# A change to a kernel

A Trainium2 kernel in Tile. Each change is traced through the code before it is run; then its result is given, and at the end why.

## The inputs

From the reference program:

~~~python
D_MODEL = 1024
BATCH = 1
SEQ = 2048
DEPTH = 1
HEAD_DIM = 64
MIX_WIDTH = D_MODEL
N_MIXERS = 4
HEADS_PER_MIXER = MIX_WIDTH // (N_MIXERS * HEAD_DIM)
GROUP_WIDTH = HEADS_PER_MIXER * HEAD_DIM
N_HEADS_TOTAL = N_MIXERS * HEADS_PER_MIXER
QUERY_BLOCK = 128
NUM_BUCKETS = 32
REL_MAX_DIST = 2048
DILATED_CONFIGS = ((128, 1), (512, 4), (2048, 16))
SWA_WINDOW = 128
SWA_KV_HEADS = HEADS_PER_MIXER // 2
DIFF_QK_DIM = HEAD_DIM // 2
CMP_LEN = 32
CMP_STRIDE = 16
CMP_HIDDEN = 256
SLC_BLOCK = 64
SLC_TOPK = 16
NSA_WINDOW = 512
NSA_BRANCHES = 3
RMS_EPS = 1e-6
NEG_INF = -1e30
FORCE_SELECT = 1e9
TINY = 1e-30
PROJ_SIZES = (
    GROUP_WIDTH, GROUP_WIDTH, GROUP_WIDTH,
    GROUP_WIDTH, SWA_KV_HEADS * HEAD_DIM, SWA_KV_HEADS * HEAD_DIM,
    GROUP_WIDTH, GROUP_WIDTH, GROUP_WIDTH,
    GROUP_WIDTH, HEAD_DIM, HEAD_DIM, HEAD_DIM, HEAD_DIM, HEAD_DIM, HEAD_DIM,
    HEADS_PER_MIXER * NSA_BRANCHES,
    MIX_WIDTH,
)
PROJ_WIDTH = sum(PROJ_SIZES)
def setup_inputs(seed: int = 0) -> dict:
    key = jax.random.key(seed)
    ks = jax.random.split(key, 15)
    nrm = lambda k, shape, sc: sc * jax.random.normal(k, shape, jnp.float32)
    return {
        'x': nrm(ks[0], (BATCH, SEQ, D_MODEL), 1.0),
        'rel_bias_table': nrm(ks[1], (NUM_BUCKETS, N_HEADS_TOTAL), 0.5),
        'norm_w': 1.0 + nrm(ks[2], (DEPTH, D_MODEL), 0.02),
        'w_in': nrm(ks[3], (DEPTH, D_MODEL, PROJ_WIDTH), D_MODEL ** -0.5),
        'w_out': nrm(ks[4], (DEPTH, MIX_WIDTH, D_MODEL), MIX_WIDTH ** -0.5),
        'qk_gain': 1.0 + nrm(ks[5], (DEPTH, 8, HEAD_DIM), 0.02),
        'qk_gain_diff': 1.0 + nrm(ks[6], (DEPTH, 2, DIFF_QK_DIM), 0.02),
        'attn_sinks': nrm(ks[7], (DEPTH, HEADS_PER_MIXER), 1.0),
        'diff_lambda': nrm(ks[8], (DEPTH, 4, DIFF_QK_DIM), 0.1),
        'diff_subln': 1.0 + nrm(ks[9], (DEPTH, HEAD_DIM), 0.02),
        'cmp_pos': nrm(ks[10], (DEPTH, 2, CMP_LEN, HEAD_DIM), 0.02),
        'cmp_w1': nrm(ks[11], (DEPTH, 2, CMP_LEN * HEAD_DIM, CMP_HIDDEN), (CMP_LEN * HEAD_DIM) ** -0.5),
        'cmp_b1': nrm(ks[12], (DEPTH, 2, CMP_HIDDEN), 0.02),
        'cmp_w2': nrm(ks[13], (DEPTH, 2, CMP_HIDDEN, HEAD_DIM), CMP_HIDDEN ** -0.5),
        'cmp_b2': nrm(ks[14], (DEPTH, 2, HEAD_DIM), 0.02),
    }
def setup_inputs(seed=0):
    import zlib
    import numpy as np
    out = dict(_drawn_inputs(seed))
    spreads = {}
    factors = {'norm_w': 5.385,
     'qk_gain': 8.0,
     'qk_gain_diff': 8.0,
     'attn_sinks': 8.0,
     'diff_lambda': 4.771,
     'diff_subln': 8.0,
     'cmp_pos': 8.0,
     'cmp_b1': 8.0,
     'cmp_b2': 8.0}
    for name, (base, spread) in spreads.items():
        noise = np.random.default_rng([zlib.crc32(name.encode()), seed]).standard_normal(out[name].shape)
        drawn = base * np.exp(spread * noise) if base else spread * noise
        out[name] = __import__('jax').numpy.asarray(drawn.astype(out[name].dtype))
    for name, factor in factors.items():
        out[name] = (out[name] * factor).astype(out[name].dtype)
    return out
~~~

## The kernel

This version passes the check below. Parts that the changes do not touch are left out, as marked.

~~~python
import math
from contextlib import ExitStack
import numpy as np
import concourse.bass as bass
import concourse.tile as tile
from concourse import mybir
from concourse._compat import with_exitstack
from concourse.masks import make_identity
F32 = mybir.dt.float32
F32R = mybir.dt.float32r
BF16 = mybir.dt.bfloat16
AF = mybir.ActivationFunctionType
OP = mybir.AluOpType
AX = mybir.AxisListType
S = 2048
D = 1024
NT = S // 128
KT = D // 128
EPS = 1e-6
NEG = -1e30
BIG = 1e9
LOW = -3.0e38
FMIN = 1.1754943508222875e-38
# ... lines 24 to 49 left out
    parts = [(d, d >= 0)]
# ... lines 51 to 61 left out
    at = 0
# ... lines 63 to 71 left out
    blk = np.zeros((128, S), np.float32)
# ... lines 73 to 79 left out
    add = np.where(forced, BIG, np.where(j > cur, NEG, 0.0)).astype(np.float32)
    sel = np.stack([mul.reshape(NT, 128, 32), add.reshape(NT, 128, 32)], 2)
    sel = np.ascontiguousarray(sel[8:].transpose(1, 0, 2, 3))
    return _onehot(), blk, sel
def rev(t, hi, n):
    stop = hi - n
    return t[:, hi:(stop if stop >= 0 else None):-1]
@with_exitstack
def tile_hybrid_heads(ctx, tc, a):
    nc = tc.nc
    PE, V, A, G = nc.tensor, nc.vector, nc.scalar, nc.gpsimd
    sy = nc.sync
    ctx.enter_context(tc.manual_schedule())
    const = ctx.enter_context(tc.tile_pool(name="const", bufs=1))
    dram = ctx.enter_context(tc.tile_pool(name="dram", bufs=1, space=bass.MemoryType.DRAM))
    ps_j = ctx.enter_context(tc.tile_pool(name="ps_j", bufs=2, space=bass.MemoryType.PSUM))
    ps_s = ctx.enter_context(tc.tile_pool(name="ps_s", bufs=2, space=bass.MemoryType.PSUM))
    ps_t = ctx.enter_context(tc.tile_pool(name="ps_t", bufs=3, space=bass.MemoryType.PSUM))
    ps_o = ctx.enter_context(tc.tile_pool(name="ps_o", bufs=1, space=bass.MemoryType.PSUM))
    T = dict(PE=0.0, ACT=0.0, DVE=0.0, POOL=0.0, SP=0.0, DMA=0.0)
    ring = {"s": [0.0] * 2, "pt": [0.0] * 3, "j": [0.0] * 2, "o": [0.0]}
    nxt = dict.fromkeys(ring, 0)
    waiting = []
    urgent = []
    fillers = []
    INF = 1e18
    LATE = 3000.0
    def op(eng, ns, after=0.0):
        T[eng] = max(T[eng], after) + ns
        return T[eng] + 120.0
    def mm(n):
        return max(107.0, 0.4167 * n)
    def av(n, ap=0):
        return 0.833 * n + 75.0 + 93.0 * ap
    def vv(n):
        return 1.042 * n + 68.0
    def mv(dst, src, after=0.0):
        sy.dma_start(dst, src)
        T["SP"] = max(T["SP"], T["PE"], after) + 475.0
        T["DMA"] = max(T["DMA"], T["SP"] + 650.0) + 4.0 * math.prod(dst.shape) / 360.0
        return T["DMA"] + 1900.0
    class Later:
        def __init__(self, ready, f):
            self.ready, self.f = ready, f
        def run(self):
            if self.f is not None:
                f, self.f = self.f, None
                f()
    def defer(ready, f):
        h = Later(ready, f)
        waiting.append(h)
        return h
    def urg():
        return max(urgent[0][0], at("pt"), free("th", 2) if urgent[0][2] else 0.0)
    def soon():
        return min([h.ready for h in waiting if h.f is not None] + [urg() for u in urgent[:1]] + [INF])
# ... lines 136 to 150 left out
    def at(tag):
        return ring[tag][nxt[tag]]
    def take(tag):
        while at(tag) == INF:
            force()
        k = nxt[tag]
        nxt[tag] = (k + 1) % len(ring[tag])
        ring[tag][k] = INF
        return tag, k
    def give(slot, t):
        ring[slot[0]][slot[1]] = t
    def force():
        h = min((h for h in waiting if h.f is not None), key=lambda h: h.ready, default=None)
# ... lines 164 to 186 left out
        return all(have(g, p) for p in range(4))
    SPLITS = {"C": 4, "A": 4, "B": 3, "D": 5}
    side, more = [], []
    queues = (more, side, fillers)
    def step_need(q):
        while q:
            f = q[0]
            if f[2] is None:
                fill_next(q)
                continue
            return f[2]() if callable(f[2]) else f[2]
        return INF
# ... lines 199 to 209 left out
    def start(name, gen, q=None):
        (fillers if q is None else q).append([name, gen, None])
    def until(cond):
        poll()
        while not cond():
            need = fill_need()
            if need <= T["PE"]:
                fill_step()
            else:
                T["PE"] = max(T["PE"], min(need, soon()))
            poll()
    def drain():
        poll()
        while waiting or urgent:
            until = soon()
            while T["PE"] < until and fill_need() <= T["PE"]:
                fill_step()
            T["PE"] = max(T["PE"], min(until, fill_need()))
            poll()
    def drive(units, nbuf=3, depth=2):
        us, steps = [], []
# ... lines 231 to 296 left out
        slot = take("pt")
        ps = ps_t.tile([128, 512], F32, name="pt")
# ... lines 299 to 329 left out
    def unit(pool, s1, banks, n, ready, close):
        return dict(pool=pool, s1=s1, banks=banks, n=n, ready=ready, close=close, split={}, pready={})
    def o_turn(ot, n, dst, wt=None):
        slot = take("pt")
        ps = ps_t.tile([128, 512], F32, name="pt")
        for i in range(n):
            PE.transpose(ps[:, i * 128:(i + 1) * 128], ot[:, i * 128:(i + 1) * 128], ident)
        e = op("PE", 107.0 * n) + 60.0
        p3 = ps[:, :n * 128].rearrange("p (t c) -> p t c", c=128)
        A.activation(dst, p3[:, :, 0:64], AF.Copy)
        e = op("ACT", av(n * 64), e)
        V.tensor_tensor(dst, dst, p3[:, :, 64:128], op=OP.add)
        e = op("DVE", vv(n * 64), e)
        give(slot, e)
        if wt is not None:
            G.tensor_tensor(dst, dst, wt.unsqueeze(2).broadcast_to([128, n, 64]), op=OP.mult)
            e = op("POOL", 147.0 + 1.67 * n * 64, e)
        return e
    def bc_row(src, n):
        return bass.AP(tensor=src.tensor, offset=src.offset, ap=[[0, 128], [1, n]])
    ident = const.tile([128, 128], F32, name="ident")
# ... lines 351 to 364 left out
    TT = {(g, j): dram.tile([256, S], F32, name="t%s%d" % (g, j))
          for g in "CDAB" for j in range(len(GROUPS[g])) if GROUPS[g][j] is not None}
    TC = [dram.tile([128, 16, 128], F32, name="tc%d" % i) for i in range(2)]
    VV = {g: dram.tile([S, VAT[g][1] * 128], F32, name="vv" + g) for g in "CDAB"}
# ... lines 369 to 371 left out
    yp_d = dram.tile([S, 256], F32, name="yp_d")
# ... lines 373 to 378 left out
    def hankel(dst, head, seg, width, c0=0):
        v = fvec[head:head + 1, SEG[seg] + c0:SEG[seg] + c0 + 1]
        return mv(dst, bass.AP(tensor=v.tensor, offset=v.offset, ap=[[1, 128], [1, width]]))
# ... lines 382 to 392 left out
        V.tensor_scalar(subln, subln, 0.8, None, op0=OP.mult)
# ... lines 394 to 428 left out
    px = ctx.enter_context(tc.tile_pool(name="px", bufs=2))
    progress = {}
    GORDER = "CDAB"
    X, xt_ready = {}, {}
# ... lines 433 to 436 left out
        xt = px.tile([128, 512], F32, name="xt")
        X[n, c] = (xt, mv(xt, a["xt"][n % NT][:, c * 512:(c + 1) * 512], xt_ready.get((n - 1, c), 0.0)))
    def x_split(n, c):
        xt, e = X[n, c]
        h = px.tile([128, 512], F32R, name="xh", bufs=3)
        l = px.tile([128, 512], F32R, name="xl", bufs=3)
        G.tensor_scalar(h, xt, 1.0, 0.0, op0=OP.mult, op1=OP.add)
# ... lines 444 to 450 left out
        X[n, c] = (h, l)
# ... lines 452 to 460 left out
    def weights(g, first=None):
        w = len(COLS[g])
        CH = ((0, 512), (512, w))
        depth = 16 if first else 4
# ... lines 465 to 467 left out
        def load(i, after=0.0):
            hf, k = divmod(i, KT)
            lo, hi = CH[hf]
            if first:
                rw = first.tile([128, 512], F32, name="raw0", bufs=16)
            else:
                rw = px.tile([128, 512], F32, name="raw", bufs=4)
            e = mv(rw[:, :hi - lo], a["w_" + g][k][:, lo:hi], after)
            if (hf, k) in locked:
                parked[hf, k] = (e, lambda: split(i, rw, e))
            else:
                defer(e, lambda: split(i, rw, e))
# ... lines 480 to 493 left out
    def project(g, first=None):
# ... lines 495 to 502 left out
        after = GORDER[GORDER.index(g) + 1:][:1]
        def row_scale(t):
            xr = first.tile([128, D], F32, name="xr", bufs=2)
            r = mv(xr, a["x"][t * 128:(t + 1) * 128, :])
            def go():
                sq = first.tile([128, D], F32, name="sqx", bufs=1)
# ... lines 509 to 518 left out
        def evac_qk(t, ps, e, st, keep):
# ... lines 520 to 523 left out
            sq = px.tile([128, 512], F32, name="sq", bufs=1)
# ... lines 525 to 530 left out
            def two():
                V.tensor_reduce(ss[:, :nh], sq[:, :nn].rearrange("p (h d) -> p h d", d=dh), AX.X, OP.add)
                e2 = op("DVE", vv(nn), e)
# ... lines 534 to 553 left out
        def values(t, ps, lo, e, then):
# ... lines 555 to 561 left out
            def low():
                V.scalar_tensor_tensor(vs[:, :nv, 64:128], vp, r1, vs[:, :nv, 0:64], op0=OP.mult, op1=OP.subtract)
                e2 = op("DVE", vv(nv * 64), e)
# ... lines 565 to 570 left out
        def gates(t, ps, e):
# ... lines 572 to 577 left out
            ng = g1 - g0
# ... lines 579 to 585 left out
        def turn(t3, j, gi, keep):
            s4 = slice((t3 - 3) * 128, (t3 + 1) * 128)
            slot = take("pt")
            ps = ps_t.tile([128, 512], F32, name="pt")
# ... lines 590 to 595 left out
            def split(src, dst, gc, e):
# ... lines 597 to 601 left out
                def low():
                    V.scalar_tensor_tensor(tl, src, gc, th, op0=OP.mult, op1=OP.subtract)
                    e2 = op("DVE", vv(512), e)
# ... lines 605 to 614 left out
            def version(v, e):
                hd = alloc("sq", 1)
                xs = px.tile([128, 512], F32, name="sq", bufs=1)
# ... lines 618 to 622 left out
                def go():
                    p = t3 // 4
                    e2 = mv(TC[v][:, :, p * 32:(p + 1) * 32], xs.rearrange("p (l c) -> p l c", l=16))
# ... lines 626 to 714 left out
    def load_k(th, tl, g, j, r0):
        for i, t_ in enumerate((th, tl)):
            for half in range(2):
                e = mv(raw(t_)[half * 64:half * 64 + 64], TT[g, j][i * 128 + r0:i * 128 + r0 + 64, :])
        return e
    def load_q(tq, src, r0, c0, n):
        for i in range(2):
            e = mv(raw(tq)[i * 64:i * 64 + 64], src[i * 128 + r0:i * 128 + r0 + 64, c0:c0 + n])
        return e
    def load_v(dst, g, col):
        return mv(raw(dst), dv(VV[g])[:, :, col * 128:(col + 1) * 128])
    def row_steps(pool, tag, bufs, q, kst, H, t, need, done, mask=None, free=None):
        nk = (t + 1) * 128
        st = {}
        steps = []
        def chunk(ci, k0):
            if ci == 0:
# ... lines 732 to 734 left out
                st["mx"] = pool.tile([128, 4], F32, name="mx", bufs=5)
# ... lines 736 to 750 left out
                V.tensor_reduce(nm, st["mx"][:, :ci + 1], AX.X, OP.max, negate=True)
# ... lines 752 to 767 left out
    def group_c():
      with tc.tile_pool(name="cs", bufs=1) as cs, tc.tile_pool(name="cw", bufs=2) as cw:
        H = cs.tile([128, S], F32, name="H")
        VS = {}
        Km = [cs.tile([128, S], F32R, name="K%d" % m) for m in range(2)]
        Qc, qready = {}, {}
        tm = {("k", p): 0.0 for p in range(4)}
        tm["v"] = 0.0
        def q_load(h, t0):
            j, r0 = h // 2, (h % 2) * 64
            for m in range(2):
                qq = cw.tile([128, 256], F32R, name="Q%d" % m)
                for c in range(4):
                    e = mv(raw(qq)[c * 32:(c + 1) * 32],
                                 TT["C", j][(c // 2) * 128 + r0 + m * 32:(c // 2) * 128 + r0 + m * 32 + 32,
                                            t0 * 128:t0 * 128 + 256])
                Qc[h, t0, m] = qq
            qready[h, t0] = e
# ... lines 786 to 799 left out
            vs = cs.tile([128, 4, 128], F32R, name="VS", bufs=6)
# ... lines 801 to 803 left out
        def make(h, t0):
            rows, part = {}, {}
            rt = {}
            den = cw.tile([128, 2, 2], F32, name="den", bufs=4)
# ... lines 808 to 854 left out
            for i in range(2):
                t = t0 + i
                s1 += row_steps(cw, "pa", 4, q(0, t), [Km[0]], H, t, need, done(i, 0))
                s1 += row_steps(cw, "pb", 1, q(1, t), [Km[1]], H, t, need, done(i, 1), free=pbfree)
            def ready(bi):
                if 0 not in rt or 1 not in rt:
                    return None
                return max(rt[0], rt[1], tm["v"])
            def close(ot):
                O = cw.tile([128, 2, 64], F32, name="O")
                rd = cw.tile([128, 4], F32, name="rd")
                V.reciprocal(rd[:, 0:2], den[:, :, 0])
                e = o_turn(ot, 2, O, rd[:, 0:2])
                sq = cw.tile([128, 64], F32, name="sqo", bufs=1)
                ss = rd[:, 2:4]
                def rest():
                    for i in range(2):
                        A.activation(sq, O[:, i], AF.Square, accum_out=ss[:, i:i + 1])
                    e2 = op("ACT", 2 * av(64, 1), e)
                    G.tensor_scalar(ss, ss, 1.0 / 64, EPS, op0=OP.mult, op1=OP.add)
                    G.tensor_tensor(ss, ss, expo[:, :2], op=OP.pow)
                    G.tensor_tensor(O, O, ss.unsqueeze(2).broadcast_to([128, 2, 64]), op=OP.mult)
                    G.tensor_tensor(O, O, subln.unsqueeze(1).broadcast_to([128, 2, 64]), op=OP.mult)
                    e3 = op("POOL", 1400.0, e2)
                    last.append(defer(e3 + LATE, lambda: mv(dv(y_d["C"])[:, t0:t0 + 2, h * 64:h * 64 + 64], O)))
                while last:
                    last.pop(0).run()
                last.append(defer(e, rest))
            return unit(cw, s1, causal_banks(rows, t0, lambda b: VS[h, b // 4][:, b % 4, :]), 2, ready, close)
        last, pbfree = [], [0.0]
        drive([(lambda h=h, t0=t0: make(h, t0)) for h in range(4) for t0 in range(0, 16, 2)])
        drain()
    KCH = const.tile([128, 128], F32R, name="KCH")
# ... lines 888 to 921 stand in the diff
            po = ps_j.tile([128, 512], F32, name="j")
            for c in range(8):
                rw, e = raws[c]
                yield max(e, tready[c // 2])
                for i in range(2):
# ... lines 927 to 932 stand in the diff
            V.tensor_tensor(h2, hx, hx, op=OP.mult)
            V.tensor_scalar(h2, h2, 0.044715, 1.0, op0=OP.mult, op1=OP.add)
            V.tensor_tensor(h2, h2, hx, op=OP.mult)
            e = op("DVE", 1500.0, e)
            give(slot, e)
            A.activation(h2, h2, AF.Tanh, scale=GELU_C)
            e = op("ACT", av(256), e)
            yield e
            V.scalar_tensor_tensor(h2, h2, 1.0, hx, op0=OP.add, op1=OP.mult)
            V.tensor_scalar(h2, h2, 0.5, None, op0=OP.mult)
            e = op("DVE", 600.0, e)
            st = {}
            def turn_h():
                slot = take("pt")
                ps = ps_t.tile([128, 512], F32, name="pt")
                for i in range(2):
                    PE.transpose(ps[:, i * 128:(i + 1) * 128], h2[:, i * 128:(i + 1) * 128], ident)
                e = op("PE", 214.0) + 60.0
                V.tensor_copy(hT, ps[:, :256])
                st["e"] = op("DVE", vv(256), e)
                give(slot, st["e"])
            urgent.append((e, turn_h, False))
            yield lambda st=st: max(st.get("e", INF), at("j"))
            slot = take("j")
            po2 = ps_j.tile([128, 512], F32, name="j")
            for i in range(2):
                PE.matmul(po2[:, 0:64], lhsT=hT[:, i * 128:(i + 1) * 128], rhs=w2[:, i * 64:(i + 1) * 64],
                          start=(i == 0), stop=(i == 1))
            e = op("PE", 428.0) + 60.0
            V.tensor_tensor(tok[ti], po2[:, 0:64], b2, op=OP.add)
# ... lines 963 to 965 left out
        A.activation(sq, kc, AF.Square, accum_out=ss)
        e = op("ACT", av(64, 1), e)
        G.tensor_scalar(ss, ss, 1.0 / 64, EPS, op0=OP.mult, op1=OP.add)
        G.tensor_tensor(ss, ss, expo[:, 0:1], op=OP.pow)
        e = op("POOL", 500.0, e)
        yield e
        for i in range(2):
            V.tensor_scalar(kd[:, i * 64:(i + 1) * 64], kc, ss, None, op0=OP.mult)
        e = op("DVE", 280.0, e)
        st = {}
        def turn_k():
            slot = take("pt")
            ps = ps_t.tile([128, 512], F32, name="pt")
            PE.transpose(ps[:, 0:128], kd, ident)
            e = op("PE", 107.0) + 60.0
            A.activation(KCH, ps[:, 0:128], AF.Copy, scale=gcol(8))
            e = op("ACT", av(128, 1), e)
            V.scalar_tensor_tensor(KCL, ps[:, 0:128], gcol(8), KCH, op0=OP.mult, op1=OP.subtract)
            st["e"] = op("DVE", vv(128), e)
            give(slot, st["e"])
        urgent.append((e, turn_k, False))
        yield lambda: st.get("e", INF)
        A.activation(VC[:, 0:64], vc, AF.Copy)
        e = op("ACT", av(64))
        V.tensor_tensor(VC[:, 64:128], vc, VC[:, 0:64], op=OP.subtract)
        op("DVE", vv(64), e)
    def group_d():
      with tc.tile_pool(name="dk", bufs=1) as dk:
        sg = dk.tile([128, 16, 12], F32, name="sg")
        mv(sg, dv(dg_d))
# ... lines 996 to 1015 stand in the diff
                    for i in range(8):
# ... lines 1017 to 1135 stand in the diff
                    if c == 0:
                        st[h] = dw.tile([128, 640], F32, name="pw%d" % h)
                    P = st[h]
                    k1 = c * 512
                    m = min(512, n - k1)
                    slot = take("s")
                    ps = ps_s.tile([128, 512], F32, name="s")
                    for i, kk in enumerate((KWH, KWL)):
                        PE.matmul(ps[:, :m], lhsT=qt(h, t), rhs=kk[:, b0 * 128 + k1:b0 * 128 + k1 + m],
                                  start=(i == 0), stop=(i == 1))
                    e = op("PE", 2 * mm(m)) + 60.0
                    V.tensor_tensor_reduce(P[:, k1:k1 + m], ps[:, :m], rev(HW[h], (t - b0) * 128 + 127 - k1, m),
                                           1.0, LOW, OP.add, OP.max, st["mx"][:, h, c:c + 1])
                    e = op("DVE", vv(m), e)
                    give(slot, e)
                    if c == nch - 1:
                        nm = st["nm"][:, h:h + 1]
                        V.tensor_reduce(nm, st["mx"][:, h, :nch], AX.X, OP.max, negate=True)
                        e = op("DVE", 130.0, e)
                        def weights():
                            A.activation(P[:, :n], P[:, :n], AF.Exp, bias=nm, accum_out=st["den"][:, h:h + 1])
                            st["e"] = op("ACT", av(n, 2), e)
                            st["h"] = st.get("h", 0) + 1
                        defer(e, weights)
                banks = []
                for b in range(n // 128):
                    banks.append(([(lambda h=h, b=b: st[h][:, b * 128:(b + 1) * 128]) for h in range(4)], 128,
                                  [(lambda b=b: VW[:, b0 + b, :], 0, 512)]))
# ... lines 1164 to 1194 stand in the diff
                def setup():
                    if t0 == 0 and h:
                        tm["l"] = tm["h"] = INF
                        def pieces():
                            tm["l"] = hankel(H[:, 0:512], 12 + h, "full", 512)
                            tm["h"] = hankel(H[:, 512:S], 12 + h, "full", S - 512, 512)
                        defer(T["DVE"], pieces)
                    if t0 % 4 == 0:
                        nh, nt = (h, t0 + 4) if t0 < 12 else (h + 1, 0)
                        if nh < 4:
                            defer(T["PE"] + LATE, lambda: q_load(nh, nt))
                def done(i):
                    def f(row, nm, nk, e):
                        A.activation(row[:, :nk], row[:, :nk], AF.Exp, bias=nm, accum_out=den[:, i:i + 1])
                        rt[i] = op("ACT", av(nk, 2), e)
                        rows[i] = row
                    return f
                def need():
                    return max(tm["h" if t0 >= 4 else "l"], qready.get((h, t0 // 4 * 4), INF))
                s1 = [(lambda: 0.0, setup)]
                for i in range(2):
                    t = t0 + i
                    s1 += row_steps(dx, "prow", 4,
                                    lambda t=t: Qc[h, t0 // 4 * 4][:, (t % 4) * 128:(t % 4 + 1) * 128],
                                    [KSH, KSL], H, t, need, done(i), (selT[:, t - 8, :], blk) if t >= 8 else None)
                def close(ot):
                    ts = slice(t0, t0 + 2)
                    O = dx.tile([128, 2, 64], F32, name="Os")
                    yp = dx.tile([128, 2, 64], F32, name="yps")
                    mv(yp, dv(yp_d)[:, ts, h * 64:h * 64 + 64])
                    V.reciprocal(den, den)
                    V.tensor_tensor(den, den, sg4[:, ts, h, 1], op=OP.mult)
                    op("DVE", 250.0)
                    e = o_turn(ot, 2, O, den)
                    G.tensor_tensor(O, O, yp, op=OP.add)
                    e = op("POOL", 420.0, e)
                    closing(defer(e + LATE, lambda: mv(dv(y_d["D"])[:, ts, h * 64:h * 64 + 64], O)))
# ... lines 1232 to 1234 left out
            drain()
    stored = {}
    grouped = set()
    def group_ab():
      with tc.tile_pool(name="as", bufs=1) as as_, tc.tile_pool(name="aw", bufs=2) as aw:
        QK = [[as_.tile([128, S], F32R, name="A" + x) for x in ("Q", "KH", "KL")],
              [wb[:, 8192 + i * S:8192 + (i + 1) * S] for i in range(3)]]
        Hs, Vs, res, vready = {}, {}, {}, {}
        tm = {}
# ... lines 1244 to 1249 left out
        def h_load(h, r):
            H = as_.tile([128, 256], F32, name="AH", bufs=2)
# ... lines 1252 to 1267 left out
        def make_a(n):
# ... lines 1269 to 1284 left out
            def scores(half):
                if half == 0:
                    st["P"] = aw.tile([128, 4, 256], F32, name="ap", bufs=3)
                    st["mx"] = aw.tile([128, 4], F32, name="amx", bufs=4)
                P, mx, O, H = st["P"], st["mx"], res[h, r], Hs[h, r]
# ... lines 1290 to 1312 left out
                def weights():
                    for j in (2 * half, 2 * half + 1):
                        n = 128 * (1 + prevs[j])
                        A.activation(P[:, j, :n], P[:, j, :n], AF.Exp, bias=O[:, q0 + j, 64:65],
                                     accum_out=O[:, q0 + j, 65:66])
                        st["e"] = op("ACT", av(n, 2), e)
                    st["half"] = st.get("half", 0) + 1
# ... lines 1320 to 1345 left out
            def close(ot):
                O = res[h, r]
                e = o_turn(ot, 4, O[:, q0:q0 + 4, 0:64])
                if q0 < 12:
                    return
                if r > 1:
                    def back():
                        od = oc_d[r][h].rearrange("(i p r) c -> p r i c", p=128, r=r)
                        if r == 16:
                            mv(od[:, :, 0], O)
                        else:
                            for rho in range(r):
                                mv(od[:, rho], O[:, rho * nb:(rho + 1) * nb, :])
                        e2 = T["DMA"] + 1900.0
                        pend.append(defer(e2, lambda: mv(O, dv(oc_d[r][h]))))
                    pend.append(defer(e, back))
                else:
                    while pend:
                        pend.pop(0).run()
                    join(h, e)
            def ready(bi):
# ... lines 1367 to 1378 left out
        pend, held = [], {}
        def join(h, e):
# ... lines 1381 to 1383 left out
            dd = as_.tile([128, 3, 16], F32, name="add")
# ... lines 1385 to 1399 left out
            def two(e1):
# ... lines 1401 to 1403 left out
                e2 = op("DVE", 500.0, e1)
# ... lines 1405 to 1412 left out
                for i in (2, 1):
                    V.tensor_tensor(R[0][:, :, 0:64], R[0][:, :, 0:64], R[i][:, :, 0:64], op=OP.add)
                    e2 = op("DVE", vv(1024), e3 if i == 1 else 0.0)
# ... lines 1416 to 1450 left out
        def make_b(n):
# ... lines 1452 to 1458 left out
            def scores(i):
                KHb, KLb, Vb, Qb, lo, _ = Bs[g, t0]
                if i == 0:
                    st["P"] = aw.tile([128, 4, 256], F32, name="ap", bufs=3).rearrange("p (i j) c -> p i j c", i=2)
                    for x in ("mx", "nm", "den"):
                        st[x] = aw.tile([128, 4], F32, name="b" + x, bufs=5)
                P, mx, nm, den = st["P"], st["mx"], st["nm"], st["den"]
# ... lines 1466 to 1486 left out
                def weights():
                    for j in range(2):
                        x = i * 2 + j
                        A.activation(P[:, i, j, :n], P[:, i, j, :n], AF.Exp, bias=nm[:, x:x + 1],
                                     accum_out=den[:, x:x + 1])
                        st[i] = op("ACT", av(n, 2), e)
# ... lines 1493 to 1500 left out
            def close(ot):
                O = aw.tile([128, 4, 64], F32, name="BO")
                nm, den = st["nm"], st["den"]
                es = aw.tile([128, 4], F32, name="bes")
                V.tensor_tensor(es.rearrange("p (i j) -> p i j", j=2), nm.rearrange("p (i j) -> p i j", j=2),
                                sink[:, 2 * g:2 * g + 2].unsqueeze(1).broadcast_to([128, 2, 2]), op=OP.add)
                e = op("DVE", 130.0)
                A.activation(es, es, AF.Exp)
                e = op("ACT", 200.0, e)
                V.tensor_tensor(den, den, es, op=OP.add)
                V.reciprocal(den, den)
                op("DVE", 300.0, e)
                e = o_turn(ot, 4, O, den)
                def store():
                    mv(dv(y_d["B"])[:, t0:t0 + 2, g * 128:g * 128 + 128], O.rearrange("p (t j) d -> p t (j d)", j=2))
                    stored[t0] = stored.get(t0, 0) + 1
                while blast:
                    blast.pop(0).run()
                blast.append(defer(e + LATE, store))
# ... lines 1520 to 1531 left out
        drive([(lambda n=n: make_a(n)) for n in range(len(ORDER))] + [(lambda n=n: make_b(n)) for n in range(len(BORDER))],
              depth=3)
        drain()
    def out_proj(gs, c0, last):
        W, wready = {}, {}
        CH = [(k, c) for c in range(2) for k in range(4)]
        def w_load(i, after=0.0):
            k, c = CH[i]
            rw = px.tile([128, 512], F32, name="raw", bufs=4)
# ... lines 1541 to 1559 left out
        def load(t):
            rows = slice(t * 128, (t + 1) * 128)
            yt = px.tile([128, 512], F32, name="xt")
            for i, g in enumerate(gs):
                mv(yt[:, i * 256:(i + 1) * 256], y_d[g][rows, :])
            gt = px.tile([128, 512], F32, name="raw", bufs=4)
            Z[t] = (yt, gt, mv(gt, gate_d[rows, c0:c0 + 512]))
# ... lines 1567 to 1575 left out
            th = px.tile([128, 512], F32, name="sq", bufs=1)
# ... lines 1577 to 1590 left out
            ps = ps_t.tile([128, 512], F32, name="pt")
# ... lines 1592 to 1645 left out
    with tc.tile_pool(name="first", bufs=1) as fp:
# ... lines 1647 to 1663 left out
    drain()
# ... lines 1665 to 1668 left out
    onehot, blk, sel = _consts()
# ... lines 1670 to 1711 left out
~~~

## The check

Each version is built for the chip and then run in the instruction-level simulator with its race detector on. The run must end, and the outputs must be finite and agree with the reference within bounds. A version can fail by a data race, a semaphore race, a deadlock, NaN or inf, wrong values, a read of memory that it has not written, or a refusal by the build. The simulator fills memory that was never written with NaN and refuses most reads of bytes that still belong to an earlier tile. Tile gives a tile its slot at its first write; tiles of one tag take their slots in the order in which the code first writes them, while other ready work may be reordered; a deadlock over slots is found when the kernel is built. The race detector takes semaphore waits and drains, with what follows from them, as order. Queue order serves between TensorE's matmuls and transposes, except in the row-tile case below; on another engine it does not order a compute instruction's write after an earlier compute instruction's read, whatever the distance. It also counts as data races, when nothing orders them, two engines on one PSUM bank and 32-partition quadrant, reads included; two matmuls from different row tiles of one tiling mode into one bank and quadrant; and two Pool instructions in which different Q7 cores both read or both write the same 16 partitions, the cores being counted from each operand's start partition. A wait on an engine's compute instruction covers its earlier compute instructions. Most reads of SBUF or PSUM bytes last written under another tensor's name are refused, padding included.

## Change 1, to the kernel above

~~~diff
--- before.py
+++ after.py
@@ -888,34 +888,33 @@
     KCL = const.tile([128, 128], F32R, name="KCL")
     VC = const.tile([128, 128], F32R, name="VC")
     def compress(cm):
-        parts = [cm.tile([128, 512], F32, name="part%d" % i) for i in range(3)]
+        parts = [cm.tile([128, 512], F32, name="part%d" % i) for i in range(2)]
         hx, h2 = parts[0][:, 0:256], parts[0][:, 256:512]
-        hT, b1 = parts[1][:, 0:256], parts[1][:, 256:512]
-        w2, kd = parts[2][:, 0:128], parts[2][:, 128:256]
-        b2, sq = parts[2][:, 256:320], parts[2][:, 320:384]
-        tok = [parts[2][:, 384:448], parts[2][:, 448:512]]
+        hT, kd, sq = parts[0][:, 0:256], parts[0][:, 0:128], parts[0][:, 128:192]
+        b1, w2, b2 = parts[1][:, 0:256], parts[1][:, 256:384], parts[1][:, 384:448]
+        tok = [parts[1][:, 448:512], cm.tile([128, 64], F32, name="tok1")]
         ss = cm.tile([128, 1], F32, name="css")
         for ti in range(2):
             stacks, tready = {}, {}
             def tokens(q):
-                xt = cm.tile([128, 512], F32, name="xt", bufs=4).rearrange("p (k c) -> p k c", k=4)
+                xt = cm.tile([128, 512], F32, name="xt", bufs=2).rearrange("p (k c) -> p k c", k=4)
                 sh = q // 2
                 src = TC[sh][ti * 64:ti * 64 + 64].rearrange("p (k e) c -> p k e c", e=2)
                 for h in range(2):
                     tready[q] = mv(xt[h * 64:h * 64 + 64, :, 0:128 - sh], src[:, (q % 2) * 4:(q % 2) * 4 + 4, h, sh:128])
                 stacks[q] = xt
-            for q in range(4):
+            for q in range(2):
                 tokens(q)
             mv(b1, bc_row(a["cmp_b1"][ti], 256))
             mv(b2, bc_row(a["cmp_b2"][ti], 64))
             mv(w2.rearrange("p (k d) -> p k d", k=2), a["cmp_w2"][ti].rearrange("(k p) d -> p k d", p=128))
             raws = {}
             def load(c):
-                rw = cm.tile([128, 512], F32, name="raw", bufs=16)
+                rw = cm.tile([128, 512], F32, name="raw", bufs=2)
                 e = mv(rw.rearrange("p (k f) -> p k f", k=2),
                        a["cmp_w1"][ti, c * 256:(c + 1) * 256, :].rearrange("(k p) f -> p k f", p=128))
                 raws[c] = (rw, e)
-            for c in range(8):
+            for c in range(2):
                 load(c)
             yield lambda: at("j")
             slot = take("j")
@@ -927,6 +926,10 @@
                     PE.matmul(po[0:127, 0:256], lhsT=stacks[c // 2][:, (c % 2) * 2 + i, 0:127],
                               rhs=rw[:, i * 256:(i + 1) * 256], start=(c == 0 and i == 0), stop=(c == 7 and i == 1))
                     op("PE", 427.0)
+                if c + 2 < 8:
+                    load(c + 2)
+                if c % 2 and c < 4:
+                    tokens(c // 2 + 2)
             e = T["PE"] + 120.0
             V.memset(hx, 0.0)
             V.tensor_tensor(hx[0:127], po[0:127, 0:256], b1[0:127], op=OP.add)
@@ -996,20 +999,43 @@
         A.activation(sg, sg, AF.Tanh, scale=0.5)
         V.tensor_scalar(sg, sg, 0.5, 0.5, op0=OP.mult, op1=OP.add)
         sg4 = sg.rearrange("p t (h b) -> p t h b", b=3)
-        selT = dk.tile([128, 8, 128], BF16, name="selT")
         last = []
         def closing(f):
             while last:
                 last.pop(0).run()
             last.append(f)
-        with tc.tile_pool(name="dq", bufs=1) as dq:
-          with tc.tile_pool(name="cm", bufs=1) as cm:
-            tm = {}
+        HC = [dk.tile([128, 152], F32, name="HC%d" % h) for h in range(4)]
+        tm = {}
+        def queries(pool):
+            Qh, ready = {}, {}
+            def load(t):
+                for h in range(4):
+                    Qh[t, h] = pool.tile([128, 256], F32R, name="DQ%d" % h)
+                    ready[t] = load_q(Qh[t, h], TT["D", h // 2], (h % 2) * 64, t * 128, 256)
+            load(0)
+            return (lambda h, t: Qh[t // 2 * 2, h][:, (t % 2) * 128:(t % 2 + 1) * 128]), ready, load
+        def weigh(pool, ot, t, br, den, Y, first):
+            o4 = None if first else pool.tile([128, 4, 64], F32, name="o4")
+            wt = pool.tile([128, 4], F32, name="wt")
+            V.reciprocal(wt, den)
+            V.tensor_tensor(wt, wt, sg4[:, t, :, br], op=OP.mult)
+            op("DVE", 250.0)
+            dst = Y.rearrange("p (h d) -> p h d", d=64)
+            e = o_turn(ot, 4, dst if first else o4, wt)
+            if not first:
+                G.tensor_tensor(dst, dst, o4, op=OP.add)
+                e = op("POOL", 690.0, e)
+            closing(defer(e + LATE, lambda: mv(yp_d[t * 128:(t + 1) * 128, :], Y)))
+        with tc.tile_pool(name="dq", bufs=1) as dq, tc.tile_pool(name="dw", bufs=2) as dw:
             KWH = dq.tile([128, S], F32R, name="KWH")
             KWL = dq.tile([128, S], F32R, name="KWL")
             VW = dq.tile([128, 16, 128], F32R, name="VW")
             HW = [dq.tile([128, 640], F32, name="HW%d" % h) for h in range(4)]
-            HC = [dq.tile([128, 152], F32, name="HC%d" % h) for h in range(4)]
+            qt, qready, q_load = queries(dw)
+            for h in range(4):
+                tm["w"] = hankel(HW[h], 12 + h, "win", 640)
+            load_k(KWH, KWL, "D", 2, 64)
+            tm["v"] = load_v(VW, "D", 1)
             def loads():
                 for h in range(4):
                     v = fvec[12 + h:13 + h, SEG["cmp"]:SEG["cmp"] + 1]
@@ -1017,119 +1043,18 @@
                         tm["c"] = mv(HC[h][i * 16:(i + 1) * 16, :],
                                      bass.AP(tensor=v.tensor, offset=v.offset + i, ap=[[159, 16], [1, 152]]))
                         yield T["SP"]
-                for h in range(4):
-                    tm["w"] = hankel(HW[h], 12 + h, "win", 640)
-                    yield T["SP"]
-                load_k(KWH, KWL, "D", 2, 64)
-                yield T["SP"]
-                tm["v"] = load_v(VW, "D", 1)
-            start("cmp", compress(cm), side)
-            step_need(side)
             start("loads", loads(), more)
-            until(lambda: not side and not more)
-          with tc.tile_pool(name="dw", bufs=2) as dw:
-            Qh, qready = {}, {}
-            def q_load(t):
-                for h in range(4):
-                    Qh[t, h] = dw.tile([128, 256], F32R, name="DQ%d" % h)
-                    qready[t] = load_q(Qh[t, h], TT["D", h // 2], (h % 2) * 64, t * 128, 256)
-            q_load(0)
-            def qt(h, t):
-                return Qh[t // 2 * 2, h][:, (t % 2) * 128:(t % 2 + 1) * 128]
-            def weigh(ot, t, br, den, Y, first):
-                o4 = None if first else dw.tile([128, 4, 64], F32, name="o4")
-                wt = dw.tile([128, 4], F32, name="wt")
-                V.reciprocal(wt, den)
-                V.tensor_tensor(wt, wt, sg4[:, t, :, br], op=OP.mult)
-                op("DVE", 250.0)
-                dst = Y.rearrange("p (h d) -> p h d", d=64)
-                e = o_turn(ot, 4, dst if first else o4, wt)
-                if not first:
-                    G.tensor_tensor(dst, dst, o4, op=OP.add)
-                    e = op("POOL", 690.0, e)
-                    closing(defer(e + LATE, lambda: mv(yp_d[t * 128:(t + 1) * 128, :], Y)))
-            def cmp_unit(t, Ys):
-                n = 32 * ((8 * t + 8 + 31) // 32)
-                st = {}
-                def scores():
-                    if t % 2 == 0 and t + 2 < 16:
-                        defer(T["PE"] + LATE, lambda: q_load(t + 2))
-                    Ys[t] = dw.tile([128, 256], F32, name="Y", bufs=3)
-                    slot = take("s")
-                    ps = ps_s.tile([128, 512], F32, name="s")
-                    P = dw.tile([128, 4, 128], F32, name="pc4")
-                    mx = dw.tile([128, 4], F32, name="mxc")
-                    den = dw.tile([128, 4], F32, name="denc", bufs=4)
-                    st.update(P=P, den=den)
-                    for h in range(4):
-                        for i, kk in enumerate((KCH, KCL)):
-                            PE.matmul(ps[:, h * 128:h * 128 + n], lhsT=qt(h, t), rhs=kk[:, :n],
-                                      start=(i == 0), stop=(i == 1))
-                    e = op("PE", 8 * 107.0) + 60.0
-                    for h in range(4):
-                        V.tensor_tensor_reduce(P[:, h, :n], ps[:, h * 128:h * 128 + n], rev(HC[h], 31 + 8 * t, n),
-                                               1.0, LOW, OP.add, OP.max, mx[:, h:h + 1])
-                    e = op("DVE", 4 * vv(n), e)
-                    give(slot, e)
-                    V.tensor_scalar(mx, mx, -5e29, -1.0, op0=OP.max, op1=OP.mult)
-                    e = op("DVE", 130.0, e)
-                    def weights():
-                        for h in range(4):
-                            A.activation(P[:, h, :n], P[:, h, :n], AF.Exp, bias=mx[:, h:h + 1],
-                                         accum_out=den[:, h:h + 1])
-                        st["e"] = op("ACT", 4 * av(n, 2), e)
-                    defer(e, weights)
-                def close(ot):
-                    V.tensor_scalar(st["den"], st["den"], 1e-30, None, op0=OP.max)
-                    weigh(ot, t, 0, st["den"], Ys[t], True)
-                    if t >= 8:
-                        choose(t, st["P"], st["den"], n)
-                bank = ([(lambda h=h: st["P"][:, h, :n]) for h in range(4)], n, [(lambda: VC[:n, :], 0, 512)])
-                return unit(dw, [(lambda: max(at("s"), tm["c"], qready.get(t // 2 * 2, INF)), scores)], [bank], 4,
-                            lambda bi: st.get("e"), close)
-            def choose(t, P, den, n):
-                selc = dw.tile([128, 2, 32], F32, name="selc", bufs=1)
-                mv(selc, a["sel"][:, t - 8])
-                rd = dw.tile([128, 4], F32, name="rdc")
-                V.reciprocal(rd, den)
-                pn = dw.tile([128, 4, 128], F32, name="pn4", bufs=1)
-                for h in range(4):
-                    V.tensor_scalar(pn[:, h, :n], P[:, h, :n], rd[:, h:h + 1], None, op0=OP.mult)
-                V.scalar_tensor_tensor(pn[:, :, :n], pn[:, :, :n], FMIN, pn[:, :, :n], op0=OP.is_ge, op1=OP.mult)
-                sm = dw.tile([128, 132], F32, name="sm", bufs=1)
-                G.memset(sm, 0.0)
-                V.tensor_tensor(pn[:, 0:2, :n], pn[:, 0:2, :n], pn[:, 2:4, :n], op=OP.add)
-                V.tensor_tensor(sm[:, 1:n + 1], pn[:, 0, :n], pn[:, 1, :n], op=OP.add)
-                op("DVE", 4 * 140.0 + 600.0 + 340.0 + 200.0)
-                ng = dw.tile([128, 128], F32, name="ng", bufs=2)
-                G.memset(ng, 0.0)
-                im = dw.tile([128, 32], F32, name="im")
-                V.tensor_reduce(im, sm[:, 1:129].rearrange("p (j c) -> p j c", c=4), AX.X, OP.add)
-                V.tensor_tensor(im, im, sm[:, 0:125:4], op=OP.add)
-                V.tensor_tensor(im, im, selc[:, 0, :], op=OP.mult)
-                V.tensor_tensor(im, im, selc[:, 1, :], op=OP.add)
-                m8 = dw.tile([128, 16], F32, name="m8")
-                V.max(m8[:, 0:8], im)
-                V.match_replace(im, m8[:, 0:8], im, -2e30)
-                V.max(m8[:, 8:16], im)
-                V.match_replace(im, m8[:, 8:16], im, -2e30)
-                V.tensor_scalar(ng[:, 0:32], im, -1.5e30, NEG, op0=OP.is_gt, op1=OP.mult)
-                e = op("DVE", 1200.0)
-                def turn_ng():
-                    slot = take("pt")
-                    pt = ps_t.tile([128, 512], F32, name="pt")
-                    PE.transpose(pt[:, 0:128], ng, ident)
-                    e2 = op("PE", 107.0) + 60.0
-                    V.tensor_copy(selT[:, t - 8, :], pt[:, 0:128])
-                    give(slot, op("DVE", vv(128), e2))
-                urgent.append((e + 4000.0, turn_ng, False))
-            def win_unit(t, Ys):
+            start("cmp", compress(dq), side)
+            def win_unit(t):
                 b0 = max(0, t - 4)
                 n = (t + 1 - b0) * 128
                 nch = 1 + (n > 512)
                 st = {}
                 def scores(h, c):
                     if h == 0 and c == 0:
+                        if t % 2 == 0 and t + 2 < 16:
+                            defer(T["PE"] + LATE, lambda: q_load(t + 2))
+                        st["Y"] = dw.tile([128, 256], F32, name="Y")
                         st["mx"] = dw.tile([128, 4, 2], F32, name="mxw")
                         st["nm"] = dw.tile([128, 4], F32, name="nmw")
                         st["den"] = dw.tile([128, 4], F32, name="denw", bufs=4)
@@ -1164,31 +1089,112 @@
                 s1 = [(lambda: max(at("s"), tm["w"], qready.get(t // 2 * 2, INF)), lambda h=h, c=c: scores(h, c))
                       for h in range(4) for c in range(nch)]
                 return unit(dw, s1, banks, 4, lambda bi: st["e"] if st.get("h") == 4 else None,
-                            lambda ot: weigh(ot, t, 2, st["den"], Ys[t], False))
-            us = []
-            Ys = {}
-            for t in range(16):
-                us.append(lambda t=t: cmp_unit(t, Ys))
-                us.append(lambda t=t: win_unit(t, Ys))
-            drive(us)
+                            lambda ot: weigh(dw, ot, t, 2, st["den"], st["Y"], True))
+            drive([(lambda t=t: win_unit(t)) for t in range(16)])
+            until(lambda: not side and not more)
             drain()
             closing(Later(0.0, lambda: None))
-        with tc.tile_pool(name="ds", bufs=1) as ds_, tc.tile_pool(name="dx", bufs=2) as dx:
-            KSH = ds_.tile([128, S], F32R, name="KSH")
-            KSL = ds_.tile([128, S], F32R, name="KSL")
-            blk = ds_.tile([128, S], BF16, name="blk")
-            VS = ds_.tile([128, 16, 128], F32R, name="VSs")
-            H = ds_.tile([128, S], F32, name="Hs")
+        with tc.tile_pool(name="ds", bufs=1) as ds_:
+          selT = ds_.tile([128, 8, 128], BF16, name="selT")
+          KSH = ds_.tile([128, S], F32R, name="KSH")
+          KSL = ds_.tile([128, S], F32R, name="KSL")
+          blk = ds_.tile([128, S], BF16, name="blk")
+          VS = ds_.tile([128, 16, 128], F32R, name="VSs")
+          H = ds_.tile([128, S], F32, name="Hs")
+          with tc.tile_pool(name="dc", bufs=2) as dw:
+            qt, qready, q_load = queries(dw)
+            load_k(KSH, KSL, "D", 2, 0)
+            tm["h"] = tm["l"] = hankel(H, 12, "full", S)
+            load_v(VS, "D", 0)
+            mv(blk, a["blk"])
+            sm = dw.tile([128, 132], F32, name="sm", bufs=1)
+            G.memset(sm, 0.0)
+            ngs = [dw.tile([128, 128], F32, name="ng%d" % i, bufs=1) for i in range(2)]
+            for ng in ngs:
+                G.memset(ng, 0.0)
+            def cmp_unit(t):
+                n = 32 * ((8 * t + 8 + 31) // 32)
+                st = {}
+                def scores():
+                    if t % 2 == 0 and t + 2 < 16:
+                        defer(T["PE"] + LATE, lambda: q_load(t + 2))
+                    Y = dw.tile([128, 256], F32, name="Y", bufs=3)
+                    mv(Y, yp_d[t * 128:(t + 1) * 128, :])
+                    if t >= 8:
+                        st["sel"] = dw.tile([128, 2, 32], F32, name="selc", bufs=3)
+                        mv(st["sel"], a["sel"][:, t - 8])
+                    slot = take("s")
+                    ps = ps_s.tile([128, 512], F32, name="s")
+                    P = dw.tile([128, 4, 128], F32, name="pc4")
+                    mx = dw.tile([128, 4], F32, name="mxc")
+                    den = dw.tile([128, 4], F32, name="denc", bufs=4)
+                    st.update(P=P, den=den, Y=Y)
+                    for h in range(4):
+                        for i, kk in enumerate((KCH, KCL)):
+                            PE.matmul(ps[:, h * 128:h * 128 + n], lhsT=qt(h, t), rhs=kk[:, :n],
+                                      start=(i == 0), stop=(i == 1))
+                    e = op("PE", 8 * 107.0) + 60.0
+                    for h in range(4):
+                        V.tensor_tensor_reduce(P[:, h, :n], ps[:, h * 128:h * 128 + n], rev(HC[h], 31 + 8 * t, n),
+                                               1.0, LOW, OP.add, OP.max, mx[:, h:h + 1])
+                    e = op("DVE", 4 * vv(n), e)
+                    give(slot, e)
+                    V.tensor_scalar(mx, mx, -5e29, -1.0, op0=OP.max, op1=OP.mult)
+                    e = op("DVE", 130.0, e)
+                    def weights():
+                        for h in range(4):
+                            A.activation(P[:, h, :n], P[:, h, :n], AF.Exp, bias=mx[:, h:h + 1],
+                                         accum_out=den[:, h:h + 1])
+                        st["e"] = op("ACT", 4 * av(n, 2), e)
+                    defer(e, weights)
+                def close(ot):
+                    V.tensor_scalar(st["den"], st["den"], 1e-30, None, op0=OP.max)
+                    weigh(dw, ot, t, 0, st["den"], st["Y"], False)
+                    if t >= 8:
+                        choose(t, st["P"], st["den"], n, st["sel"])
+                bank = ([(lambda h=h: st["P"][:, h, :n]) for h in range(4)], n, [(lambda: VC[:n, :], 0, 512)])
+                return unit(dw, [(lambda: max(at("s"), tm["c"], qready.get(t // 2 * 2, INF)), scores)], [bank], 4,
+                            lambda bi: st.get("e"), close)
+            def choose(t, P, den, n, selc):
+                rd = dw.tile([128, 4], F32, name="rdc")
+                V.reciprocal(rd, den)
+                pn = dw.tile([128, 4, 128], F32, name="pn4", bufs=1)
+                for h in range(4):
+                    V.tensor_scalar(pn[:, h, :n], P[:, h, :n], rd[:, h:h + 1], None, op0=OP.mult)
+                V.scalar_tensor_tensor(pn[:, :, :n], pn[:, :, :n], FMIN, pn[:, :, :n], op0=OP.is_ge, op1=OP.mult)
+                V.tensor_tensor(pn[:, 0:2, :n], pn[:, 0:2, :n], pn[:, 2:4, :n], op=OP.add)
+                V.tensor_tensor(sm[:, 1:n + 1], pn[:, 0, :n], pn[:, 1, :n], op=OP.add)
+                op("DVE", 4 * 140.0 + 600.0 + 340.0 + 200.0)
+                ng = ngs[t % 2]
+                im = dw.tile([128, 32], F32, name="im")
+                V.tensor_reduce(im, sm[:, 1:129].rearrange("p (j c) -> p j c", c=4), AX.X, OP.add)
+                V.tensor_tensor(im, im, sm[:, 0:125:4], op=OP.add)
+                V.tensor_tensor(im, im, selc[:, 0, :], op=OP.mult)
+                V.tensor_tensor(im, im, selc[:, 1, :], op=OP.add)
+                m8 = dw.tile([128, 16], F32, name="m8")
+                V.max(m8[:, 0:8], im)
+                V.match_replace(im, m8[:, 0:8], im, -2e30)
+                V.max(m8[:, 8:16], im)
+                V.match_replace(im, m8[:, 8:16], im, -2e30)
+                V.tensor_scalar(ng[:, 0:32], im, -1.5e30, NEG, op0=OP.is_gt, op1=OP.mult)
+                e = op("DVE", 1200.0)
+                def turn_ng():
+                    slot = take("pt")
+                    pt = ps_t.tile([128, 512], F32, name="pt")
+                    PE.transpose(pt[:, 0:128], ng, ident)
+                    e2 = op("PE", 107.0) + 60.0
+                    V.tensor_copy(selT[:, t - 8, :], pt[:, 0:128])
+                    give(slot, op("DVE", vv(128), e2))
+                urgent.append((e + 4000.0, turn_ng, False))
+            drive([(lambda t=t: cmp_unit(t)) for t in range(16)], depth=3)
+            drain()
+            closing(Later(0.0, lambda: None))
+          with tc.tile_pool(name="dx", bufs=2) as dx:
             Qc, qready = {}, {}
-            tm = {}
             def q_load(h, t0):
                 Qc[h, t0] = dx.tile([128, 512], F32R, name="Qs")
                 qready[h, t0] = load_q(Qc[h, t0], TT["D", h // 2], (h % 2) * 64, t0 * 128, 512)
             q_load(0, 0)
-            load_k(KSH, KSL, "D", 2, 0)
-            tm["h"] = tm["l"] = hankel(H, 12, "full", S)
-            load_v(VS, "D", 0)
-            mv(blk, a["blk"])
             def make(h, t0):
                 rows, rt = {}, {}
                 den = dx.tile([128, 2], F32, name="dens", bufs=6)
~~~

### Trace

1. The diff, hunk by hunk.
   - `compress`: `parts` shrinks from 3 to 2 and `hT`, `kd`, `sq` move into `parts[0][:, 0:256]`, over `hx`. `tok[1]` becomes its own tile. `xt` goes from 4 buffers to 2 and `raw` from 16 to 2.
   - The chunk loop gains `load(c + 2)` and `tokens(c // 2 + 2)`.
   - `group_d` head: `HC` and `tm` move to `dk`. `queries` and `weigh` become shared helpers. `KWH`, `KWL`, `VW`, `HW` load up front, and `compress(dq)` runs beside the window units.
   - `win_unit` goes first and writes `Y` (2 buffers) to `yp_d`.
   - `selT` moves to `ds_`, and pool `dc` (default 2 buffers) holds the compressed units. They reload `Y` from `yp_d`, share `sm` and `ngs`, and run under `drive(..., depth=3)`.
   - `dx` opens after `dc` closes.

2. Do the `compress` aliases clobber anything?
   - `hx` is last read by `V.scalar_tensor_tensor(h2, h2, 1.0, hx, ...)`. `hT` is first written by `V.tensor_copy(hT, ps[:, :256])`, which depends on transposes of the finished `h2`, so the overwrite follows.
   - At ti=1, `V.memset(hx, 0.0)` follows the second-layer matmuls that read `hT`, and Tile tracks that overlap.
   - `sq` and `kd` come after the loop and occupy disjoint columns 128:192 and 0:128.
   - `b1` takes 0:256, `w2` 256:384, `b2` 384:448 and `tok[0]` 448:512. These are disjoint, so `tok[0]` survives ti=1.

3. Does two-deep streaming close?
   - c=0: `raws[0]` is read, then `load(2)` takes its slot after the matmuls.
   - c=1: `load(3)`, then `tokens(2)` takes the slot of `stacks[0]`, last read at c=1.
   - c=3: `load(5)`, then `tokens(3)` replaces `stacks[1]`, last read at c=3.
   - c=4 reads `stacks[2]`, which is present. c=5 issues `load(7)`. c=6 and c=7 load nothing and read `stacks[3]`.
   - For `sh=1`, column 127 is unwritten, but lhsT takes `0:127`. Every read has an earlier writer.

4. Is the interleaved `po` accumulation safe? It holds a `j` slot while window scores use `ps_s`. Those are different PSUM tiles, hence different banks, so their start flags cannot clear `po`'s written bits. `give(slot, e)` comes after the evacuation.

5. Are moved names written before use?
   - `tm["w"]`, `tm["v"]` and `qready[0]` are set before `drive`.
   - `tm["c"]` and `KCH`, `KCL`, `VC` are needed only in the compressed phase. They are closed by `until(lambda: not side and not more)`.
   - `HC` lies in `dk` and outlives `dq`. Its 8 pieces of 16 partitions cover 128.
   - `tm` is kept for the selected phase, so `tm["h"]` and `tm["l"]` persist.

6. Window units and `Y` with 2 buffers.
   - `st["Y"]` is first written in `o_turn` inside `close(t)`.
   - `closing` at t-1 has already popped the store of `Y(t-2)`, and 2 slots suffice.
   - `pw%d` has 2 buffers for the default depth of 2. That matches group C, where `"pa", 4` holds two rows per unit for two units.
   - P is last read by the transposes here, not in `close`. Nothing printed contradicts this phase.

7. Space.
   - First phase, per partition: `compress` adds 4096 + 256 + 4096 + 4096 = 12544 bytes to `dq`.
   - Leaving `dw`: `pc4` 4096, one `Y` 1024, `o4` 2048, `pn4` 2048, `ng` 1024, `sm` 528 and small tiles. `selT` also leaves with 2048.
   - The net change is about zero. The second phase is smaller than the later one with its 32 KiB of `prow`.

8. Shared `sm` and `ngs`.
   - Column 0 of `sm` and the columns beyond n+1 stay zero. n grows from 96 to 128, and each unit rewrites `1:n+1`.
   - For `ng`, columns 32:128 stay zero. Its rewrite for t+2 must follow `turn_ng(t)`, which sits on `urgent` at `e + 4000.0`.
   - Were `choose(t+2)` issued first, Tile would order the late transpose after the new write and `selT` would be wrong. Close-to-close spacing depends on the omitted `drive`, so this stays possible only.

9. How many compressed units are open at once, against the buffers?
   - `P` is `pc4` with the default 2 buffers, `mxc` 2, `denc` 4, `Y` 3, and the call has `depth=3`.
   - The other depth-3 caller, `group_ab`, gives its P tile `ap` `bufs=3`, and gives `nm` and `den`, which `close` reads, `bufs=5`. Depth 2 callers hold P for two units. So depth appears to be the number of units whose scores may be issued before the oldest is transposed. The body of `drive` is left out.
   - Early units by the model: scores(0) costs PE 856 ns, then DVE about 405 + 130, then ACT about 1150, so it is ready near 2700. scores(1) ends at 1712 and scores(2) at 2568, with an `s` bank free by about 1450. scores(2) also waits for `qready[2]`, whose `q_load(2)` scores(0) defers by `LATE`, so by these figures it follows transposes(0).
   - Would the other order alone hang? The vector write of `P(2)` waits for the PE reads of `P(0)`. Those depend on ACT weights already issued, and PE is not blocked by the vector queue. For t < 8 it can resolve.

10. A middle trip, t=8, where `close` also calls `choose(t, st["P"], st["den"], n, st["sel"])`.
   - `choose` reads P on the vector engine: `V.tensor_scalar(pn[:, h, :n], P[:, h, :n], rd[:, h:h + 1], ...)`.
   - scores(10) performs `V.tensor_tensor_reduce(P[:, h, :n], ...)`, the first write of the third `pc4` tile. It needs the slot of `P(8)`.
   - That slot is released only after `choose(8)`, which lies behind the transposes, the splits, the value matmuls and `o_turn`. With three units open, scores(10) is issued before `close(8)`.
   - The kernel is under `tc.manual_schedule()`, and the Trainium skill's ScalarE/VectorE queue is strict FIFO. The vector queue then holds write(10) ahead of read(8): write(10) waits for the release, and the release waits for a read behind it.
   - In the old order a window unit stood between compressed ones, so cmp(t+2) was four units on at depth 2. That spacing is gone.

11. The same with `Y`, 3 buffers.
   - It is now written at scores by `mv(Y, yp_d[...])`, and `Y(t)` is freed by the store, deferred by `LATE` or popped at close(t+1).
   - If scores(t+3) precedes close(t+1), the load blocks the sync queue ahead of the store that frees it. This is a second cycle of the same kind.

12. Weighing. The compression, window, alias and space checks close. The stale `ng` hazard is possible but met later and less surely. The strongest fault is `pc4` with 2 slots against depth 3 and a vector read in `close`, a slot cycle that the build would find before any value is compared. The doubt is the unseen `drive`, which could hold scores back. The forecast is a deadlock over slots.

Verdict before the run: it deadlocks (chance of passing: 30 in 100).

### Result

The version deadlocked.

~~~text
DeadlockException: Deadlock detected!
Tile Y_14192 (needed by I-14193, InstDMACopy from kernel.py::117) is waiting for a slot of tag 'Y' (without tag= or offset=, a tile's tag is its name) of pool 'dc' (bufs=3); all of that tag's slots are held by Y_13990, Y_14048, Y_14167.
Tile pc4_14172 (needed by I-14183, InstCustomDveAnt from kernel.py::1138) is waiting for a slot of tag 'pc4' (without tag= or offset=, a tile's tag is its name) of pool 'dc' (bufs=2); all of that tag's slots are held by pc4_13995, pc4_14053.
Tile j_14306 (needed by I-14307, InstMatmult from kernel.py::672) is waiting for a slot of tag 'j' (without tag= or offset=, a tile's tag is its name) of pool 'ps_j' (bufs=2); all of that tag's slots are held by j_14093, j_14257.
If the tiles on a line above must be live at the same time, raise bufs= for their tag or give some of them another tag.
  line 1714, in kernel: with tile.TileContext(nc) as tc:
~~~

## Trying a fix

Step 10 found it: in `dc`, pc4_14172 (line 1138) lacks a slot while pc4_13995 and pc4_14053 await `choose`. Step 11 matches Y_14192. j_14306 is likely blocked behind. Tiles spanning scores to `close` need slots for every open unit; `Y` needs one more, for its deferred store.

~~~diff
--- before.py
+++ after.py
@@ -1110,5 +1110,5 @@
             sm = dw.tile([128, 132], F32, name="sm", bufs=1)
             G.memset(sm, 0.0)
-            ngs = [dw.tile([128, 128], F32, name="ng%d" % i, bufs=1) for i in range(2)]
+            ngs = [dw.tile([128, 128], F32, name="ng%d" % i, bufs=1) for i in range(4)]
             for ng in ngs:
                 G.memset(ng, 0.0)
@@ -1119,14 +1119,14 @@
                     if t % 2 == 0 and t + 2 < 16:
                         defer(T["PE"] + LATE, lambda: q_load(t + 2))
-                    Y = dw.tile([128, 256], F32, name="Y", bufs=3)
+                    Y = dw.tile([128, 256], F32, name="Y", bufs=6)
                     mv(Y, yp_d[t * 128:(t + 1) * 128, :])
                     if t >= 8:
-                        st["sel"] = dw.tile([128, 2, 32], F32, name="selc", bufs=3)
+                        st["sel"] = dw.tile([128, 2, 32], F32, name="selc", bufs=5)
                         mv(st["sel"], a["sel"][:, t - 8])
                     slot = take("s")
                     ps = ps_s.tile([128, 512], F32, name="s")
-                    P = dw.tile([128, 4, 128], F32, name="pc4")
-                    mx = dw.tile([128, 4], F32, name="mxc")
-                    den = dw.tile([128, 4], F32, name="denc", bufs=4)
+                    P = dw.tile([128, 4, 128], F32, name="pc4", bufs=5)
+                    mx = dw.tile([128, 4], F32, name="mxc", bufs=5)
+                    den = dw.tile([128, 4], F32, name="denc", bufs=5)
                     st.update(P=P, den=den, Y=Y)
                     for h in range(4):
@@ -1166,5 +1166,5 @@
                 V.tensor_tensor(sm[:, 1:n + 1], pn[:, 0, :n], pn[:, 1, :n], op=OP.add)
                 op("DVE", 4 * 140.0 + 600.0 + 340.0 + 200.0)
-                ng = ngs[t % 2]
+                ng = ngs[t % 4]
                 im = dw.tile([128, 32], F32, name="im")
                 V.tensor_reduce(im, sm[:, 1:129].rearrange("p (j c) -> p j c", c=4), AX.X, OP.add)
~~~

Five slots cover three units ahead plus those between transposes and `close`; six cover `Y` until its store. Four `ng` tiles make a late `turn_ng` less likely to read a rewritten one. The additions come to about 10.6 KB per partition in `dc`, below the room that `dx` takes with 32 KiB of `prow`. The hidden `drive` might run further ahead than five units, and a race or wrong value after this build stage could still show, so some doubt stays. Chance of passing: 77 in 100.

The patched version passed the check.

The run confirms that the patched counts build and pass; the patched version was not run on a chip. It cures the fault: tiles that live from `scores` past the next units get slots, with no added order. It gives up about 10.6 KiB per partition in `dc`. The counts five and six guess at the left-out `drive`. The `selc`, `mxc`, `denc` and `ngs` hunks had no run alone, so none is proven needed.

## Why change 1 failed

The deciding rule comes from the message: a tile's first write waits while all slots of its tag are held. It closes into a cycle when, under `tc.manual_schedule()`, every held slot's last reader is written behind that waiting write on the same engine, since each engine then issues its instructions in the order written. Before the change, a window unit stood between compressed ones, `drive` was called with its default depth of 2, and `Y` was produced by `o_turn` rather than loaded at scores.

On a chip. The build stops while the instructions are being ordered, so no program exists and nothing reaches a chip.

The trace in hindsight. Steps 10 and 11 decided it, and the message confirms both tags.

Step 9 is false in two figures. "ready near 2700" is 3082 and "free by about 1450" is 1561, since every `op` returns 120 more and PE adds 60.

Steps 9 to 11 rested on the left-out body of `drive`. The result settles that doubt: a fourth unit's `Y` load was written while three `Y` tiles were held.

Step 8's stale `ng` doubt was never run alone. The patched version has four `ng` tiles, so a tile is rewritten four units on instead of two. That widens the distance but puts no order between `turn_ng(t)` and the rewrite.

To carry over. When units of one kind are made adjacent or driven deeper, count for each tag the units whose first write is issued before the oldest unit's last read or store, including reads in `close`, and compare with `bufs`, the pool default included. A count above `bufs` is only a wait, unless the release depends on work queued behind the waiting write.
